# A change to a kernel

A Trainium2 kernel in Tile. Each change is traced through the code before it is run; then its result is given, and at the end why.

## The inputs

From the reference program:

~~~python
D_MODEL = 1024
BATCH = 1
SEQ = 512
DEPTH = 1
D_MIX = D_MODEL
D_LRU = D_MIX // 2
LRU_BLOCKS = 8
LRU_BLOCK = D_LRU // LRU_BLOCKS
CONV_WIDTH = 4
LRU_C = 8.0
N_HEADS = 8
N_KV_HEADS = 2
GQA_GROUP = N_HEADS // N_KV_HEADS
HEAD_DIM = (D_MIX - D_LRU) // N_HEADS
D_ATTN = N_HEADS * HEAD_DIM
WINDOW = 128
BLOCK_Q = 128
D_FF = 2816
RMS_EPS = 1e-6
D_IN = 2 * D_LRU + (N_HEADS + 2 * N_KV_HEADS) * HEAD_DIM
MASK_VALUE = -1e30
kernel_name = "hybrid_rglru_swa_sink_macaron"
_drawn_inputs = setup_inputs
def setup_inputs(seed: int = 0) -> dict:
    key = jax.random.key(seed)
    ks = jax.random.split(key, 32)
    f32 = jnp.float32
    def nrm(k, shape, scale):
        return jax.random.normal(k, shape, f32) * scale
    def gain(k, n):
        return 1.0 + 0.05 * jax.random.normal(k, (DEPTH, n), f32)
    u = jax.random.uniform(ks[13], (DEPTH, D_LRU), f32, 0.9, 0.999)
    return {
        "x": jax.random.normal(ks[0], (BATCH, SEQ, D_MODEL), f32),
        "ffn1_pre_g": gain(ks[1], D_MODEL),
        "ffn1_w_gu": nrm(ks[2], (DEPTH, D_MODEL, 2 * D_FF), D_MODEL ** -0.5),
        "ffn1_w_down": nrm(ks[3], (DEPTH, D_FF, D_MODEL), D_FF ** -0.5),
        "ffn1_post_g": gain(ks[4], D_MODEL),
        "mix_pre_g": gain(ks[5], D_MODEL),
        "w_in": nrm(ks[6], (DEPTH, D_MODEL, D_IN), D_MODEL ** -0.5),
        "conv_w": nrm(ks[7], (DEPTH, CONV_WIDTH, D_LRU), CONV_WIDTH ** -0.5),
        "conv_b": nrm(ks[8], (DEPTH, D_LRU), 0.01),
        "w_rg": nrm(ks[9], (DEPTH, LRU_BLOCKS, LRU_BLOCK, LRU_BLOCK), LRU_BLOCK ** -0.5),
        "b_rg": nrm(ks[10], (DEPTH, D_LRU), 0.01),
        "w_ig": nrm(ks[11], (DEPTH, LRU_BLOCKS, LRU_BLOCK, LRU_BLOCK), LRU_BLOCK ** -0.5),
        "b_ig": nrm(ks[12], (DEPTH, D_LRU), 0.01),
        "lru_lambda": jnp.log(u) - jnp.log1p(-u),
        "sinks": nrm(ks[14], (DEPTH, N_HEADS), 1.0),
        "g_lru_out": gain(ks[15], D_LRU),
        "g_attn_out": gain(ks[16], D_ATTN),
        "w_o": nrm(ks[17], (DEPTH, D_MIX, D_MODEL), D_MIX ** -0.5),
        "mix_post_g": gain(ks[18], D_MODEL),
        "ffn2_pre_g": gain(ks[19], D_MODEL),
        "ffn2_w_gu": nrm(ks[20], (DEPTH, D_MODEL, 2 * D_FF), D_MODEL ** -0.5),
        "ffn2_w_down": nrm(ks[21], (DEPTH, D_FF, D_MODEL), D_FF ** -0.5),
        "ffn2_post_g": gain(ks[22], D_MODEL),
    }
def setup_inputs(seed=0):
    import zlib
    import numpy as np
    out = dict(_drawn_inputs(seed))
    spreads = {}
    factors = {'conv_b': 2.778, 'b_rg': 39.638, 'b_ig': 28.127, 'ffn2_post_g': 3.582}
    for name, (base, spread) in spreads.items():
        noise = np.random.default_rng([zlib.crc32(name.encode()), seed]).standard_normal(out[name].shape)
        drawn = base * np.exp(spread * noise) if base else spread * noise
        out[name] = __import__('jax').numpy.asarray(drawn.astype(out[name].dtype))
    for name, factor in factors.items():
        out[name] = (out[name] * factor).astype(out[name].dtype)
    return out
~~~

## The kernel

This version passes the check below. Parts that the changes do not touch are left out, as marked.

~~~python
from contextlib import ExitStack
import concourse.bass as bass
import concourse.tile as tile
from concourse import mybir
from concourse.masks import make_identity
from concourse._compat import with_exitstack
F32 = mybir.dt.float32
F32R = mybir.dt.float32r
U8 = mybir.dt.uint8
AF = mybir.ActivationFunctionType
ALU = mybir.AluOpType
AX = mybir.AxisListType
P = 128
T = 512
NB = T // P
D = 1024
KD = D // P
F = 2816
FC = F // P
# ... lines 20 to 26 left out
NW = 8
# ... lines 28 to 34 left out
AHEAD = 4
# ... lines 36 to 41 left out
class Weights:
    def __init__(self):
        self.raws, self.tiles, self.left, self.units = [], {}, [], []
        self.loaded = self.rounded = self.split = self.taken = 0
        self.ready, self.todo, self.owed = {}, [], []
    def raw(self, load):
        self.raws.append(load)
        self.left.append(0)
        return len(self.raws) - 1
    def unit(self, raw, cast, low, pre=None):
        self.units.append((raw, cast, low, pre))
# ... lines 53 to 56 left out
    def load_one(self):
        if self.loaded < len(self.raws):
            self.tiles[self.loaded] = self.raws[self.loaded]()
            self.loaded += 1
    def round(self):
        if self.rounded < len(self.units):
# ... lines 63 to 65 left out
            self.ready[self.rounded] = cast(self.tiles[raw])
            self.rounded += 1
    def fill(self, n, early=False):
        while self.split < min(self.taken + n, len(self.units)):
            if self.rounded == self.split:
                self.round()
            raw, _, low, _ = self.units[self.split]
            low(self.tiles[raw], *self.ready[self.split])
            self.split += 1
            self.left[raw] -= 1
            if not self.left[raw]:
                if self.owed:
                    self.owed.pop(0)()
                else:
                    self.load()
            if early and self.rounded == self.split:
                self.round()
    def later(self, n, fn, *args):
        self.todo.append((self.taken + n, fn, args))
    def take(self, ahead=AHEAD):
        self.fill(1 + ahead, ahead >= AHEAD)
        self.taken += 1
        todo, self.todo = self.todo, []
        for i, fn, args in todo:
            if i <= self.taken:
                fn(*args)
            else:
                self.todo.append((i, fn, args))
        return self.ready.pop(self.taken - 1)
@with_exitstack
def tile_layer(ctx: ExitStack, tc: tile.TileContext, out: bass.AP, **ins: bass.AP):
    nc = tc.nc
    pe, dve, act, pool, sync = nc.tensor, nc.vector, nc.scalar, nc.gpsimd, nc.sync
    const = ctx.enter_context(tc.tile_pool(name="const", bufs=1))
    big = ctx.enter_context(tc.tile_pool(name="big", bufs=1))
    wpool = ctx.enter_context(tc.tile_pool(name="wpool", bufs=1))
    tmp = ctx.enter_context(tc.tile_pool(name="tmp", bufs=2))
    small = ctx.enter_context(tc.tile_pool(name="small", bufs=4))
    psum = ctx.enter_context(tc.tile_pool(name="psum", bufs=8, space=bass.MemoryType.PSUM))
    hbm = ctx.enter_context(tc.tile_pool(name="hbm", bufs=1, space=bass.MemoryType.DRAM))
    E = mybir.EngineType
    ctx.enter_context(tc.manual_schedule(engines={E.PE, E.DVE, E.Activation, E.Pool, E.SP}))
    ALL = slice(0, T)
    HALF = [slice(0, T // 2), slice(T // 2, T)]
    HALF_D = [slice(0, T), slice(T, D)]
    def bank(name):
        return psum.tile([P, T], F32, tag="bank", name=name)
    def t2k(name, dt=F32):
        return big.tile([P, T], dt, tag="t2k", name=name, bufs=NT2K)
    spare = []
# ... lines 116 to 121 stand in the diff
        return tmp.tile([P, w], dt, tag="w", name=name, bufs=NW)
    W = Weights()
    w1, w2, w_in, w_o = ins["ffn1_w_gu"], ins["ffn2_w_gu"], ins["w_in"], ins["w_o"]
    def load_raw(srcs, nk, w, name):
        raw = wpool.tile([P, nk * w], F32, tag="raw", name=f"raw_{name}", bufs=NRAW).rearrange("p (k c) -> p k c", k=nk)
        o = 0
        for src in srcs:
            n = src.shape[1]
# ... lines 130 to 143 left out
    def w_tiles(nk, c, name):
        return (wpool.tile([P, nk, c], F32R, tag="whi", name=f"whi_{name}", bufs=NWS),
                wpool.tile([P, nk, c], F32R, tag="wlo", name=f"wlo_{name}", bufs=NWS))
    def add_unit(r, part, nk, c, name, low=dve):
        def two(t, like):
            return t.rearrange("p k (i d) -> p k i d", i=2) if len(like.shape) == 4 else t
        def cast(raw):
            x, (hi, lo) = part(raw), w_tiles(nk, c, name)
            for ks in shared.parts if low is shared else [slice(0, nk)]:
                act.copy(two(hi, x)[:, ks], x[:, ks])
            return hi, lo
        def take_low(raw, hi, lo):
            x = part(raw)
            low.tensor_sub(two(lo, x), x, two(hi.bitcast(F32), x))
# ... lines 158 to 169 left out
    def add_quad(w_gu, f, name):
        half = slice(0, D // 2), slice(D // 2, D)
        srcs = [[w_gu[0, ks, o + f * P:o + (f + 2) * P] for o in (0, F)] for ks in half]
        rx, ry = (W.raw(lambda i=i: load_raw(srcs[i], 4, 4 * P, f"{name}{'xy'[i]}{f}_")) for i in range(2))
        gate, up = slice(0, 2 * P), slice(2 * P, 4 * P)
        a, c, b, d = (rx, gate), (rx, up), (ry, gate), (ry, up)
        def of(block):
            return W.tiles[block[0]][:, :, block[1]]
        def unit(block, n, pre=None):
            def cast(raw):
                assert ry < W.loaded
                hi, lo = w_tiles(4, 2 * P, f"{name}{n}{f}_")
                act.copy(hi, of(block))
                return hi, lo
            def low(raw, hi, lo):
                dve.tensor_sub(lo, of(block), hi.bitcast(F32))
            W.unit(block[0], cast, low, pre)
        def combine(fn, o, x, y):
            return lambda: fn(of(o), of(x), of(y))
        unit(a, "p")
        unit(c, "q", combine(dve.tensor_sub, c, a, c))
        unit(c, "r", combine(dve.tensor_sub, c, d, c))
        unit(b, "s", combine(dve.tensor_add, a, c, a))
        unit(a, "t", combine(dve.tensor_sub, b, b, c))
        unit(d, "u")
        unit(b, "v")
    def add_octo(w_gu, f, name):
        def srcs(half, q):
            r = half * (D // 2) + q * 2 * P
            return [w_gu[0, r:r + 2 * P, o + f * P:o + (f + 4) * P] for o in (0, F)]
        rx, ry = ([W.raw(lambda half=half, q=q: load_raw(srcs(half, q), 2, 8 * P, f"{name}{'xy'[half]}{f}{q}_")) for q in range(2)] for half in range(2))
        gate, up = slice(0, T), slice(T, 2 * T)
        def of(block):
            return W.tiles[block[0]][:, :, block[1]]
        def unit(block, n, pre=None):
            def cast(raw):
                hi, lo = w_tiles(2, T, f"{name}{n}{f}_")
                act.copy(hi, of(block))
                return hi, lo
            def low(raw, hi, lo):
                dve.tensor_sub(lo, of(block), hi.bitcast(F32))
            W.unit(block[0], cast, low, pre)
        def combine(fn, o, x, y):
            def run():
                assert max(o[0], x[0], y[0]) < W.loaded
                fn(of(o), of(x), of(y))
            return run
        blocks = [((x, gate), (x, up), (y, gate), (y, up)) for x, y in zip(rx, ry)]
        for i, n in enumerate("pqrstuv"):
            for a, c, b, d in blocks:
                unit((a, c, c, b, a, d, b)[i], n, {
                    "q": combine(dve.tensor_sub, c, a, c), "r": combine(dve.tensor_sub, c, d, c),
                    "s": combine(dve.tensor_add, a, c, a), "t": combine(dve.tensor_sub, b, b, c)}.get(n))
    def add_seven_down(wd, f, name):
        rx, ry = (W.raw(lambda i=i: load_raw([wd[0, (f + k) * P:(f + k + 2) * P, HALF_D[i]] for k in (0, 2)], 2, D, f"{name}{'yx'[i]}d{f}_")) for i in (1, 0))
        first, second = HALF_D
        b11, b21, b12, b22 = (ry, first), (ry, second), (rx, first), (rx, second)
        def of(block):
            return W.tiles[block[0]][:, :, block[1]]
# ... lines 229 to 236 left out
        def combine(fn, o, x, y):
            def run():
                assert max(o[0], x[0], y[0]) < W.loaded
                fn(of(o), of(x), of(y))
# ... lines 241 to 246 left out
        unit(b21, "u")
        unit(b11, "v")
    for add in add_pair([w1[0, :, o + P:o + 2 * P] for o in (0, F)], KD, "second", (dve, pool)):
        add()
    GROUPS1 = [(0, 4), (4, 8), (8, 12), (12, 16), (16, 22)]
    for g, (f0, f1) in enumerate(GROUPS1):
        if g == 0:
# ... lines 254 to 265 stand in the diff
    O2 = 2 * C
    O3 = O2 + C
    for c in (0, 2):
        for add in add_cols(w_in, c, KD, "xl", 0, (dve, shared if c else dve)):
            add()
    for add in add_pair([w_in[0, :, O3:O3 + 2 * P]], KD, "kv"):
        add()
    def add_q(j0):
# ... lines 274 to 286 left out
    def add_down(f, n, dh):
        r = W.raw(lambda: load_raw([ins["ffn2_w_down"][0, f * P:(f + n) * P, dh * T:(dh + 1) * T]], n, T, f"bd{f}{dh}"))
        for i in range(0, n, 2):
            add_unit(r, lambda raw, i=i: raw[:, i:i + 2, :], 2, T, f"bd{f + i}{dh}")
    for f0, f1 in GROUPS2:
        for f in range(f0, f1, 2):
            (add_gate_up if f < CLASSIC2 else add_quad)(w2, f, "b")
        if SEVEN_DOWN2[0] <= f0 < SEVEN_DOWN2[1]:
            add_seven_down(ins["ffn2_w_down"], f0, "b")
        elif f1 < FC:
            for dh in range(2):
                for f in range(f0, f1, 4):
                    add_down(f, min(4, f1 - f), dh)
        else:
            for f in range(f0, f1, 4):
                for dh in range(2):
                    add_down(f, min(4, f1 - f), dh)
# ... lines 304 to 306 left out
    xn = [[t2k(f"xn{b}{hf}") for hf in range(2)] for b in range(NB)]
    rows_t = t2k("rows")
    g1rows = rows_t[:KD, P:2 * P]
    first_raw = {}
    def load_x(half, hf):
        for b in (2 * half, 2 * half + 1):
            sync.dma_start(xn[b][hf], ins["x"][0, b * P:(b + 1) * P, hf * T:(hf + 1) * T])
    for i in range(2):
        load_x(0, i)
        for o in (0, F):
            r = first_raw[o, i] = t2k(f"first{o}{i}").rearrange("p (k c) -> p k c", k=4)
            sync.dma_start(r, w1[0, i * T:(i + 1) * T, o:o + P].rearrange("(k p) c -> p k c", p=P))
# ... lines 319 to 365 left out
    def product(w, xs, sl=ALL, name="", hooks=()):
# ... lines 367 to 388 left out
    class InvRms:
        def __init__(self, accs, mean, half, name, eps=eps):
            self.accs, self.mean, self.half, self.name, self.eps = accs, mean, half, name, eps
        def stats(self):
            self.ps = ps = bank(f"rms_{self.name}")
            for i in range(2):
                b = 2 * self.half + i
# ... lines 396 to 410 left out
    def stream():
        xs = [wpool.tile([P, 4 * T], F32, tag="raw", name=f"xT{i}", bufs=NRAW) for i in range(2)]
        return xs, [x[:, c * T:(c + 1) * T] for x in xs for c in range(4)]
    x_tiles, xT = stream()
    xT_hbm = [hbm.tile([P, 4 * T], F32, name=f"xT_hbm{i}") for i in range(2)]
    def x_parts(name):
        return [(t2k(f"xh_{name}{c}", F32R), t2k(f"xl_{name}{c}", F32R)) for c in range(KD)]
# ... lines 418 to 421 left out
    class Next:
        def __init__(self, name, pre=None, gain=None, dealt=False):
# ... lines 424 to 427 left out
            self.acc = tmp.tile([P, T], F32, tag="acc", name=f"acc_n{name}", bufs=3)
            self.rms = [InvRms([self.acc], mean_d, h, f"n{name}{h}") for h in range(2)]
            self.R = None
# ... lines 431 to 434 left out
        def sum_squares(self, h):
            sl = HALF[h]
            for c in range(KD):
                if c == 0:
                    act.activation(self.acc[:, sl], xT[c][:, sl], AF.Square)
                else:
                    sq = square(xT[c][:, sl], sl, f"n{self.name}{c}{h}")
                    (dve if h else pool).tensor_add(self.acc[:, sl], self.acc[:, sl], sq)
# ... lines 443 to 445 left out
        def spread(self):
            if self.R is None:
                self.R = big.tile([P, T], F32, tag="R", name=f"R_{self.name}")
                for h in range(2):
                    act.copy(self.R[:, HALF[h]], self.rms[h].spread())
        def sums(self, k):
# ... lines 452 to 460 left out
            for x, c in ((xa, k), (xb, k + 4)):
                dve.scalar_tensor_tensor(x.rearrange("p (b t) -> p b t", b=NB) if self.dealt else x, dealt(xT[c]), self.gain(c), dealt(self.R), op0=ALU.mult, op1=ALU.mult)
# ... lines 463 to 470 left out
        def lows(self, k):
# ... lines 472 to 475 left out
            for s, h, x, names in zip(("b2", "t13", "t24"), highs, xs, (("b21", "b22"), ("t1", "t3"), ("t2", "t4"))):
                lo = t2k(f"{s}l_{n}", F32R)
# ... lines 478 to 480 left out
    class Residual:
        def __init__(self, name, gain):
            self.name, self.gain, self.two = name, gain, False
            self.ys = [None] * KD
            self.acc, self.acc2 = (tmp.tile([P, T], F32, tag="acc", name=f"acc{i}_{name}", bufs=3) for i in "ab")
            self.rms = [InvRms([self.acc2], mean_d, h, f"{name}{h}") for h in range(2)]
        def chunk(self, c, ps, part=None, eng=pool, first=None):
            if part is not None:
                (dve.tensor_sub if c >= KD // 2 else dve.tensor_add)(part, ps, part)
            else:
                part = t2k(f"y_{self.name}{c}")
                dve.tensor_copy(part, ps)
            self.ys[c] = part
            self.two = self.two or eng is not pool
            acc = self.acc if eng is pool else self.acc2
            if (c == 0) if first is None else first:
                act.activation(acc, part, AF.Square)
            else:
                eng.tensor_add(acc, acc, square(part, ALL, f"{self.name}{c}"))
        def late(self, c, ps, part, h):
            sl = HALF[h]
            if part is not None:
                self.ys[c] = part
                (dve.tensor_sub if c >= KD // 2 else dve.tensor_add)(part[:, sl], ps[:, sl], part[:, sl])
            else:
                if self.ys[c] is None:
                    self.ys[c] = t2k(f"y_{self.name}{c}")
# ... lines 508 to 510 left out
        def late_add(self, h, first):
            sl = HALF[h]
            if first and not self.two:
                dve.tensor_add(self.acc2[:, sl], self.acc[:, sl], self.sq)
                return
            if first:
                dve.tensor_add(self.acc2[:, sl], self.acc2[:, sl], self.acc[:, sl])
# ... lines 518 to 524 left out
    def boundary(res, late, xs, parts, nxt, name):
# ... lines 526 to 531 left out
        def steps(ks, h, bc):
# ... lines 533 to 541 left out
        def spread_a():
            spread(0)
            steps((0, 1), 0, bcs[0])
# ... lines 545 to 568 left out
        ws = [W.take(0) for _ in range(4)]
        banks = [bank(f"{name}n{i}") for i in range(4)]
# ... lines 571 to 582 left out
        for k in range(0, KD, 2):
            steps((k, k + 1), 1, bcs[1])
# ... lines 585 to 594 left out
    class Hidden:
        def __init__(self, name, nxt):
            self.name, self.nxt, self.hs, self.g, self.u = name, nxt, {}, {}, {}
        def gate(self, f, pg):
            gs = self.g[f] = wt(f"gs{self.name}{f}")
            dve.tensor_mul(gs, pg, self.nxt.R)
            act.activation(gs, gs, AF.Silu)
        def up(self, f, pu):
            us = self.u[f] = wt(f"us{self.name}{f}")
            dve.tensor_mul(us, pu, self.nxt.R)
        def both(self, f, eng):
            eng.tensor_mul(self.u[f], self.u[f], self.g.pop(f))
        def split(self, f):
            us, n = self.u.pop(f), f"{self.name}{f}"
            hh, hl = t2k(f"hh{n}", F32R), t2k(f"hl{n}", F32R)
            act.copy(hh, us)
            dve.tensor_sub(hl, us, hh.bitcast(F32))
            self.hs[f] = (hh, hl)
        def high(self, name, x):
            hh = t2k(f"hh{name}", F32R)
            act.copy(hh, x)
            self.forms[name] = hh, x
        def low(self, name):
            hh, x = self.forms[name]
            hl = t2k(f"hl{name}", F32R)
            dve.tensor_sub(hl, x, hh.bitcast(F32))
            self.forms[name] = hh, hl
        def form(self, name, x):
            self.high(name, x)
            self.low(name)
        def seven_left(self, f, x, second):
            self.blocks[second, 0] = x
            self.form("a12" if second else "a11", x)
        def seven_right(self, f, x, second):
            self.blocks[second, 1] = x
            a11, a21 = self.blocks[0, 0], self.blocks[0, 1]
            if not second:
                s3 = wt(f"s3{self.name}{f}")
                dve.tensor_sub(s3, a11, a21)
                self.form("s3", s3)
                return
            a12, a22 = self.blocks[1, 0], x
            s1, s2, s4 = (wt(f"{s}{self.name}{f}") for s in ("s1", "s2", "s4"))
            dve.tensor_sub(s1, a22, a21)
            dve.scalar_tensor_tensor(s2, s1, -1.0, a11, op0=ALU.mult, op1=ALU.subtract)
            for name, y in (("a22", a22), ("s1", s1), ("s2", s2)):
                W.later(1, self.high, name, y)
            def last_sum():
                dve.scalar_tensor_tensor(s4, s2, -1.0, a12, op0=ALU.mult, op1=ALU.subtract)
# ... lines 644 to 653 stand in the diff
                    o, js = b[:, HALF[j]], slice(j * P, (j + 1) * P)
                    for k in range(4):
                        xh, xl = self.nxt.t[form, k]
                        for i, (w, x) in enumerate(((hi, xh), (hi, xl), (lo, xh))):
                            pe.matmul(o, w[:, k, js], x, start=first and i + j + k == 0, stop=k == 3 and i == 2, skip_group_check=True)
            def low_parts(x, h):
                if seven_down:
                    (self.seven_right if h else self.seven_left)(f, x, last)
# ... lines 662 to 666 left out
                for j in range(2):
                    act.copy(own(hs[j][0]), like(x[:, HALF[j]]))
                for j in range(2):
                    hh, hl = hs[j]
                    dve.tensor_sub(own(hl), like(x[:, HALF[j]]), own(hh.bitcast(F32)))
            def last_half():
                dve.tensor_mul(g1, g1, u4)
            A, D, B = (bank(f"{s}{n}") for s in "adb")
            p1, p7, u4 = (wt(f"{s}{n}") for s in ("p1", "p7", "u4"))
# ... lines 676 to 681 stand in the diff
            seven(A, "t2", False)
            act.copy(u2, A)
            beside(2)
            seven(B, "b21", False)
            W.later(1, act.activation, p1, B, AF.Silu)
            beside(3)
            seven(A, "t1", False)
            act.copy(u4, A)
            beside(4)
            W.later(1, dve.tensor_add, u4, p7, u4)
            seven(D, "t4", False)
            dve.tensor_add(u2, u2, D)
            dve.tensor_mul(u2, p1, u2)
            W.later(1, low_parts, u2, 0)
# ... lines 696 to 701 stand in the diff
            else:
                W.later(1, last_half)
                W.later(2, low_parts, g1, 1)
            if not seven_down:
                for j in range(2):
                    self.hs[f + j] = hs[j]
        def octo(self, f, beside):
            n = f"{self.name}{f}"
            def did(i):
                for fn in beside.get(i, ()):
                    fn()
            h_hbm = hbm.tile([4 * P, T], F32, name=f"h_{n}")
            def seven(b, form, first, i):
                for q in range(2):
                    hi, lo = W.take()
                    for tb in range(2):
                        blk = slice(tb * P, (tb + 1) * P)
                        for k in range(2):
                            xh, xl = self.nxt.t[form, 2 * q + k]
                            for j, (x, w) in enumerate(((xh, hi), (xl, hi), (xh, lo))):
                                pe.matmul(b[tb], x[:, blk], w[:, k, :], start=first and q + k + j == 0, stop=q + k == 2 and j == 2, skip_group_check=True)
                    did(i + q / 2)
            def each(fn, *args):
                for xs in zip(*args):
                    fn(*xs)
            def turned(xs, h):
                for tb, x in enumerate(xs):
                    dve.transpose(z.rearrange("p (j n b) -> p b j n", n=32, b=NB)[:, 2 * h + tb], x.rearrange("p (j n) -> p j n", n=32))
                def put():
                    for i in range(4):
                        sync.dma_start(h_hbm[:, i * P:(i + 1) * P].rearrange("(j a) n -> a j n", a=32), z[32 * i:32 * (i + 1)].rearrange("p (j n) -> p j n", n=P))
                if h:
                    W.later(1, put)
            def pair(make, name):
                return [make(f"{name}{n}{tb}") for tb in range(2)]
# ... lines 737 to 743 stand in the diff
            seven(A, "b11", True, 0)
            each(act.copy, B, A)
            seven(Dd, "t3", True, 1)
            each(act.copy, p7, Dd)
            seven(A, "t2", False, 2)
            each(act.copy, u2, A)
            seven(B, "b21", False, 3)
# ... lines 751 to 753 left out
            W.later(1, each, add, u4, p7)
            seven(Dd, "t4", False, 5)
            each(add, u2, Dd)
            each(mul, u2, p1)
            W.later(1, turned, u2, 0)
            seven(A, "b22", False, 6)
            each(silu, g1, A)
# ... lines 761 to 767 stand in the diff
                for s in range(2):
                    for h in range(2):
                        x[s, h] = z[:, (2 * s + h) * T:(2 * s + h + 1) * T]
                        sync.dma_start(x[s, h].rearrange("p (j n) -> p j n", j=2), h_hbm[2 * s * P:2 * (s + 1) * P, HALF[h]].rearrange("(j p) n -> p j n", p=P))
# ... lines 772 to 784 stand in the diff
            def beside(i):
                for fn, k in extra.get(i, ()):
                    fn(k)
            for f in range(2, n):
                pg = product(W.take(ahead), xs, name=f"pg{self.name}{f}", hooks={4: nxt.stats} if f == 2 and nxt.R is None else {})
                if f == 2:
                    nxt.spread()
                    for i in range(2):
# ... lines 793 to 796 left out
                    beside(f)
                    for i in range(2):
                        self.split(i)
                else:
                    self.split(f - 1)
                self.gate(f, pg)
                if f > 2:
                    beside(f)
                pu = product(W.take(ahead), xs, name=f"pu{self.name}{f}")
                self.up(f, pu)
                self.both(f, pool if f < n - 1 else dve)
                if f == n - 1:
# ... lines 809 to 834 stand in the diff
            if hid.steps:
                hid.steps.pop(0)()
            for i in range(2 if form != "a11" else 0):
                st = t2k("stage")
                act.copy(st, banks[i])
                for half, dh in blocks:
                    o = part(half, dh, i)
                    pool.dma_start(o, st.rearrange("p (a b) -> p a b", a=2) if len(o.shape) == 3 else st, accum_op=ALU.add)
    n1 = Next("a", gain=lambda c: g1[:, c:c + 1], dealt=True)
    ssx = const.tile([P, 2 * NB], F32, name="ssx")
    g1 = const.tile([P, KD], F32, name="g1")
    def turn_early():
        tp = [bank(f"xtp{c}0") for c in (0, 2)]
        for i in range(2):
            for cc in range(4):
# ... lines 850 to 859 left out
    def turned_high(h, c, tp, eng=act):
        for j in range(2):
            x, g = n1.xs[c + j], g1[:, c + j:c + j + 1]
            if eng is act:
# ... lines 864 to 866 left out
    def turned_low(h, c, tp):
        for j in range(2):
            x_low(n1.xs[c + j], tp[:, HALF[j]], g1[:, c + j:c + j + 1], HALF[h])
# ... lines 870 to 872 left out
    ws = [w_tiles(KD, P, f"first{i}") for i in range(2)]
# ... lines 874 to 877 left out
        hi, lo, raw = piece(j, i)
        act.copy(hi, raw)
    def first_lo(j, i, eng=dve):
        hi, lo, raw = piece(j, i)
        eng.tensor_sub(lo, raw, hi.bitcast(F32))
    class InvRmsX(InvRms):
        def early(self):
            b = 4 * self.half
# ... lines 886 to 900 left out
    dve.tensor_copy(g1, g1_ps[:, :KD])
    spin(6)
    banks = [bank(f"a_first{i}") for i in range(4)]
    def passes(js, ks, part=0, xpart=0, stop=False):
        for j in js:
            for k in ks:
                pe.matmul(banks[j][:, HALF[0]], ws[j][part][:, k, :], n1.xs[k][xpart][:, HALF[0]],
                          start=k == 0 and part == xpart, stop=stop and k == KD - 1)
# ... lines 909 to 934 left out
    ws += [W.take(0) for _ in range(2)]
# ... lines 936 to 964 left out
    def decay_factor():
        lam = colrange("lru_lambda")
        def s4(name):
            return const.tile([P, KC], F32, name=name)
        nabs = s4("nabs")
        dve.tensor_scalar(nabs, lam, -1.0, None, op0=ALU.mult)
        dve.tensor_tensor(nabs, nabs, lam, op=ALU.min)
        z = s4("z")
        act.activation(z, nabs, AF.Exp)
        s = s4("s")
        dve.tensor_scalar(s, z, 2.0, None, op0=ALU.add)
        dve.reciprocal(s, s)
        dve.tensor_mul(s, s, z)
        s2 = s4("s2")
        dve.tensor_mul(s2, s, s)
        q = s4("q")
        dve.tensor_scalar(q, s2, 1.0 / 15, None, op0=ALU.mult)
        for n in (13, 11, 9, 7, 5, 3):
            dve.scalar_tensor_tensor(q, q, 1.0 / n, s2, op0=ALU.add, op1=ALU.mult)
        dve.scalar_tensor_tensor(q, q, 1.0, s, op0=ALU.add, op1=ALU.mult)
        ka = s4("ka")
        dve.tensor_scalar(ka, lam, 0.0, LRU_C, op0=ALU.min, op1=ALU.mult)
        dve.scalar_tensor_tensor(ka, q, -2.0 * LRU_C, ka, op0=ALU.mult, op1=ALU.add)
        nka = s4("nka")
        dve.tensor_scalar(nka, ka, -1.0, None, op0=ALU.mult)
        return ka, nka
    gw, home = {}, []
    v4 = lambda t: t.rearrange("p (a b) -> p a b", a=NB)
    up8 = t2k("up8", U8).rearrange("p (a b) -> p a b", a=NB)
    up8f = up8.rearrange("p a b -> p (a b)")
    def load_gates():
        for nm in ("w_rg", "w_ig"):
            t = t2k(f"bd_{nm}").rearrange("p (a b) -> p a b", a=KC)
            pool.memset(t, 0.0)
            src = ins[nm][0].rearrange("(c j) i o -> j i c o", j=2)
            for j in range(2):
                sync.dma_start(t[j * HD:(j + 1) * HD, :, j * HD:(j + 1) * HD], src[j])
            gw[nm] = t
    def split_gates():
        tiles = fours("gates", F32R)
        for nm, w in gw.items():
            hi, lo = (tiles.pop().rearrange("p (a b) -> p a b", a=KC) for _ in range(2))
            act.copy(hi, w)
            pool.tensor_sub(lo, w, hi.bitcast(F32))
            gw[nm] = hi, lo
    def masks():
        home.append(wide("home"))
# ... lines 1012 to 1018 left out
    hid = Hidden("a", n1)
    in_hbm = [hbm.tile([P, 2, 2, T // 2], F32, name=f"yp_a{i}") for i in range(KD // 2)]
    def in_halves(t):
        return t.rearrange("p (a b) -> p a b", a=2)
    def by_channels(banks, w, h, first):
        (hi, lo), (hh, hl_) = w, h
        for m in range(4):
            o, ms = banks[m // 2][:, HALF[m % 2]], slice(m * P, (m + 1) * P)
            for k in range(2):
                js = HALF[k]
                for i, (a, x) in enumerate(((hi, hh), (hi, hl_), (lo, hh))):
                    pe.matmul(o, a[:, k, ms], x[:, js], start=first and i + k + m % 2 == 0, stop=k == 1 and i == 2, skip_group_check=True)
    def lend(tiles):
        for x, h in zip(tiles, xT_hbm):
            pool.dma_start(h, x)
    def give_back():
        tiles, xT[:] = stream()
        for x, h in zip(tiles, xT_hbm):
            pool.dma_start(x, h)
        return tiles
    parts = [None] * KD
# ... lines 1040 to 1054 stand in the diff
        if f1 == FC:
            res = Residual("r1", lambda c: half_g[:, c:c + 1])
            for c in range(5):
                parts[c] = t2k(f"yp_a{c}")
                sync.dma_start(in_halves(parts[c]), in_hbm[c // 2][:, :, c % 2])
        for c in range(KD):
            if f1 == FC and c == 0:
                load_gates()
            if f1 == FC and c == 0:
                neg = masks()
            if f1 == FC and c == 1:
                for i in range(5, KD):
                    parts[i] = t2k(f"yp_a{i}")
                    sync.dma_start(in_halves(parts[i]), in_hbm[i // 2][:, :, i % 2])
            if f1 == FC and c == 1:
                preload(AF.Sqrt)
                x_tiles[:] = give_back()
            if f1 == FC and c == 3:
                split_gates()
            if f1 == FC and c >= KD - LATE:
                late.append((c, W.take(0)))
                W.fill(3)
                continue
            if c == 0:
                two = [W.take(), W.take()]
                pair_banks = [bank(f"ya{g}{i}") for i in range(2)]
                for k, x in enumerate(xs):
                    for w, b in zip(two, pair_banks):
                        mm3(b, w, k, x, k == 0, k == len(xs) - 1)
            b = pair_banks[c] if c < 2 else product(W.take(), xs, name=f"ya{g}{c}")
            if g == 0 and c in (0, 1, 3, 4):
                (n1.sums if c in (0, 3) else n1.lows)(2 + c // 3)
            if g == 0:
                st = t2k("stage")
                act.activation(st, b, AF.Copy, scale=-1.0 if c >= KD // 2 else 1.0)
                pool.dma_start(in_hbm[c // 2][:, :, c % 2], in_halves(st))
                if c == 4:
                    lend(x_tiles)
                    W.load(2)
            else:
                res.chunk(c, b, parts[c])
    mx = Next("mx", "mix_pre_g")
    xl_banks = boundary(res, late, xs, parts, mx, "a")
    def in_product(name, hooks=(), ahead=AHEAD):
        return product(W.take(ahead), mx.xs, name=name, hooks=hooks)
    def scaled(t, b):
        dve.tensor_mul(t, b, R)
        return t
    xcs, th, rs_, us_ = [], [], [], []
    def conv_in(ci, b):
        xp = wt(f"xp{ci}", T + 4)
        dve.memset(xp[:, :4], 0.0)
        dve.tensor_mul(xp[:, 4:], b, R)
        return xp
    def conv(c0, xps):
        for j in range(2):
            ci = c0 + j
            xcs.append(t2k(f"xc{ci}"))
# ... lines 1113 to 1117 left out
    def lru_gates(ci):
        pr, pi = bank(f"rg{ci}"), bank(f"ig{ci}")
        for ps, nm in ((pr, "w_rg"), (pi, "w_ig")):
            mm3(ps, gw[nm], ci, xc_parts[ci], True, True)
        r = t2k(f"r{ci}")
# ... lines 1123 to 1127 left out
        t = t2k(f"th{ci}")
        act.activation(t, r, AF.Tanh, scale=nka[:, ci:ci + 1])
        rs_.append(r)
        us_.append(u)
        th.append(t)
# ... lines 1133 to 1141 left out
    R = mx.R
    xps = [conv_in(ci, b) for ci, b in enumerate(xl_banks)]
    k0, q0 = home[0][:, :P], home[0][:, T:2 * T]
    def in_parts(b, first, name, low=dve):
        x = scaled(wt(name), b)
        dve.tensor_copy(first, x[:, :P])
        if name == "qT3":
            spare.extend(fours("attn", F32R))
            xh, xl = spare.pop(), spare.pop()
        else:
            xh, xl = t2k(f"{name}h", F32R), t2k(f"{name}l", F32R)
# ... lines 1153 to 1162 left out
    for j in range(4):
# ... lines 1164 to 1167 left out
        qT.append(in_parts(b, q0[:, j * P:(j + 1) * P], f"qT{j}", deferred if j == 3 else dve))
# ... lines 1169 to 1177 left out
    todo = []
    def later(i, fn, *args):
        todo.append((i, fn, args))
    def run_due(i):
        nonlocal todo
        due, todo = [t for t in todo if t[0] <= i], [t for t in todo if t[0] > i]
        for _, fn, args in due:
            fn(*args)
# ... lines 1186 to 1193 left out
    def gelu_d(ci):
        G = t2k(f"G{ci}")
        dve.scalar_tensor_tensor(G, gqs[ci], 1.0, gts[ci], op0=ALU.add, op1=ALU.mult)
        Gs[ci] = G
    def fill_steps():
        for ci in range(KC):
            w = W.take(2)
# ... lines 1201 to 1205 left out
            if ci < KC - 1:
                for d, fn in enumerate((gelu_a, gelu_b, gelu_c, gelu_d)[:4 if ci < 2 else 1]):
                    later(now + d, fn, *((ci, b) if d == 0 else (ci,)))
# ... lines 1209 to 1212 left out
    steps = fill_steps()
    def pump(n):
        for _ in range(n):
            next(steps, None)
# ... lines 1217 to 1227 left out
    hl = us_
    def scan(ci):
        dve.tensor_tensor_scan(hl[ci], rs_[ci], us_[ci], initial=0.0, op0=ALU.mult, op1=ALU.add)
# ... lines 1231 to 1254 left out
    def scores(b, n):
# ... lines 1256 to 1271 left out
        nm = small.tile([P, 4], F32, tag="nm", name=f"nm{b}{n}")
        dve.scalar_tensor_tensor(nm, mx_, -scale, nsink[:, 4 * n:4 * n + 4], op0=ALU.mult, op1=ALU.min)
        es = small.tile([P, 4], F32, tag="es", name=f"es{b}{n}")
        dve.tensor_add(es, nm, sinks[:, 4 * n:4 * n + 4])
        unit[b, n] = heads, nm, es
    def exps(b, n):
        heads, nm, es = unit[b, n]
        dsum = small.tile([P, 4], F32, tag="dsum", name=f"dsum{b}{n}")
        sc = wt(f"sc{b}{n}")
        for j in range(4):
            hs = slice(j * P, (j + 1) * P)
# ... lines 1283 to 1288 left out
    def turn_p(b, n):
        p = unit[b, n]
        pt = bank(f"pt{b}{n}")
        for j in range(4):
            hs = slice(j * P, (j + 1) * P)
# ... lines 1294 to 1302 left out
    def values(b, n):
# ... lines 1304 to 1307 left out
        for j in range(4):
            hs = slice(j * P, (j + 1) * P)
# ... lines 1310 to 1397 left out
    accl = tmp.tile([P, T], F32, tag="acc", name="acc_lru", bufs=3)
# ... lines 1399 to 1404 left out
        dve.scalar_tensor_tensor(hl[ci], gqs[ci], 1.0, hl[ci], op0=ALU.add, op1=ALU.mult)
    for ci in (0, 2, 1, 3):
        pool.tensor_mul(hl[ci], hl[ci], Gs[ci] if ci in Gs else gts[ci])
# ... lines 1408 to 1424 left out
    ws, banks = [], []
# ... lines 1426 to 1455 left out
    banks = boundary(res, late, ysp, None, n2, "m")
    hid = Hidden("b", n2)
    def mm3_out(ps, h, tb, w, k, cs, start, stop):
        (hh, hl_), (hi, lo) = h, w
# ... lines 1460 to 1472 left out
        (hi, lo), (hh, hl_) = w, h
# ... lines 1474 to 1479 left out
    for g, (f0, f1) in enumerate(GROUPS2[:-1]):
# ... lines 1481 to 1486 left out
        hs = hid.classic(f1, banks, {2.5: turns[:2], 3: turns[2:4], 3.5: [(n2.sums, 0)], 4: [(n2.lows, 0)] + turns[4:6], 4.5: [(n2.sums, 1)], 5: [(n2.lows, 1)] + turns[6:]}, AHEAD - 1)
        for dh in range(2):
# ... lines 1489 to 1496 left out
            for tb in range(NB):
                st = t2k("stage")
                act.activation(st, ybanks[tb], AF.Copy, scale=-1.0 if dh else 1.0)
                pool.dma_start(parts[tb, dh], st)
    f0, f1 = GROUPS2[-1]
    in_hbm, parts = parts, {}
    for tb in range(NB):
        for dh in range(2):
            parts[tb, dh] = t2k(f"yp_b{tb}{dh}")
            pool.dma_start(parts[tb, dh], in_hbm[tb, dh])
    hs = hid.chunks(f0, f1, ahead=5)
    x_rows = []
    for i in range(2):
        x = wpool.tile([P, 2 * D], F32, tag="raw", name=f"x_rows{i}", bufs=NRAW)
# ... lines 1511 to 1515 left out
    for dh in range(2):
# ... lines 1517 to 1525 left out
    for tb in range(NB):
        end = tb == NB - 1
        pieces = [(0, 0, T)] + ([(1, 0, T // 2), (1, T // 2, T)] if end else [(1, 0, T)])
        banks = [bank(f"ybl{tb}{i}") for i in range(len(pieces))]
        steps = [(i, f) for i in range(len(pieces)) for f in range(f0, f1)]
        if tb == 0:
            steps = [(i, f) for fs in (range(f0, f0 + 4), range(f0 + 4, f1)) for i in range(2) for f in fs]
        last = []
        ss = small.tile([P, 3], F32, tag="ss3", name=f"ss_b{tb}")
        tot = small.tile([P, 1], F32, tag="tot", name=f"tot_b{tb}")
        for i, f in steps:
            dh, c0, c1 = pieces[i]
# ... lines 1538 to 1556 left out
        for i, (dh, c0, c1) in enumerate(pieces):
# ... lines 1558 to 1582 left out
~~~

## The check

Each version is built for the chip and then run in the instruction-level simulator with its race detector on. The run must end, and the outputs must be finite and agree with the reference within bounds. A version can fail by a data race, a semaphore race, a deadlock, NaN or inf, wrong values, a read of memory that it has not written, or a refusal by the build. The simulator fills memory that was never written with NaN and refuses most reads of bytes that still belong to an earlier tile. Tile gives a tile its slot at its first write; tiles of one tag take their slots in the order in which the code first writes them, while other ready work may be reordered; a deadlock over slots is found when the kernel is built.

## Change 1, to the kernel above

~~~diff
--- before.py
+++ after.py
@@ -116,6 +116,8 @@
     def fours(name, dt):
         t = big.tile([P, NB * T], dt, tag="z", name=name, bufs=2)
         return [t[:, i * T:(i + 1) * T] for i in range(NB)]
+    def acc_tile(name):
+        return tmp.tile([P, T], F32, tag="acc", name=name, bufs=3)
     def wide(name):
         return big.tile([P, NB * T], F32, tag="z", name=name, bufs=2)
     def wt(name, w=T, dt=F32):
@@ -254,12 +256,13 @@
             for f in range(2, f1, 2):
                 add_gate_up(w1, f, "a")
         else:
-            add_octo(w1, f0, "a")
+            (add_octo if f1 < FC else add_quad)(w1, f0, "a")
             if g > 1:
                 add_seven_down(ins["ffn1_w_down"], GROUPS1[g - 1][0], "a")
             if f1 < FC:
                 continue
-            add_quad(w1, f0 + 4, "a")
+            for f in range(f0 + 2, f1, 2):
+                add_quad(w1, f, "a")
         for c in range(0, KD, 2):
             for add in add_cols(ins["ffn1_w_down"], c, f1 - f0, f"ad{g}", f0):
                 add()
@@ -644,10 +647,10 @@
                 self.high("s4", s4)
                 self.low("s1")
             self.steps = [lambda: self.low("s2"), last_sum, lambda: self.low("s4"), lambda: self.low("a22")]
-        def quad(self, f, last, ahead, seven_down=False, beside=lambda i: None):
+        def quad(self, f, last, ahead, seven_down=False, beside=lambda i: None, tiles=None):
             n = f"{self.name}{f}"
             l, r = HALF
-            hs = None if seven_down else [(t2k(f"hh{n}{j}", F32R), t2k(f"hl{n}{j}", F32R)) for j in range(2)]
+            hs = None if seven_down else [(tiles.pop(), tiles.pop()) if tiles else (t2k(f"hh{n}{j}", F32R), t2k(f"hl{n}{j}", F32R)) for j in range(2)]
             def seven(b, form, first, ahead=AHEAD):
                 hi, lo = W.take(ahead)
                 for j in range(2):
@@ -676,6 +679,7 @@
             u2, g1 = ((t2k if seven_down else wt)(f"{s}{n}") for s in ("u2", "g1"))
             seven(A, "b11", True)
             act.copy(B, A)
+            beside(0)
             seven(D, "t3", True)
             act.copy(p7, D)
             beside(1)
@@ -696,6 +700,7 @@
             beside(5)
             seven(A, "b22", False, ahead)
             act.activation(g1, A, AF.Silu)
+            beside(6)
             if last:
                 last_half()
                 low_parts(g1, 1)
@@ -737,7 +742,8 @@
             z = wide(f"z{n}")
             A, Dd, B = (pair(bank, s) for s in "adb")
             p1, p7, u4 = (pair(wt, s) for s in ("p1", "p7", "u4"))
-            u2, g1 = pair(lambda nm: tmp.tile([P, T], F32, tag="acc", name=nm, bufs=3), "u2"), pair(t2k, "g1")
+            u2 = pair(acc_tile, "u2")
+            g1 = [acc_tile(f"g1{n}0"), big.tile([P, T], F32, tag="R", name=f"g1{n}1")]
             silu = lambda o, x: act.activation(o, x, AF.Silu)
             add = lambda o, x: dve.tensor_add(o, o, x)
             mul = lambda o, x: dve.tensor_mul(o, o, x)
@@ -761,7 +767,7 @@
             W.later(1, each, mul, g1, u4)
             W.later(1, turned, g1, 1)
             return h_hbm
-        def seven_forms_of(self, f, h_hbm):
+        def seven_forms_of(self, f, h_hbm, two):
             x = {}
             def fetch():
                 z = wide(f"hx{self.name}{f}")
@@ -772,13 +778,12 @@
             def begin():
                 self.forms, self.blocks = {}, {}
                 self.seven_left(f, x[0, 0], 0)
-            return {2: [fetch], 3.5: [begin], 4.5: [lambda: self.seven_right(f, x[0, 1], 0)], 5: [lambda: self.seven_left(f, x[1, 0], 1)],
-                    5.5: [lambda: self.seven_right(f, x[1, 1], 1)], 6: [lambda: self.steps.pop(0)()]}
-        def fetched(self, f, h_hbm):
-            for c in range(f, f + 4):
-                x = t2k(f"hx{self.name}{c}")
-                sync.dma_start(x, h_hbm[(c - f) * P:(c - f + 1) * P])
-                self.u[c] = x
+            right = [lambda: self.seven_right(f, x[0, 1], 0)]
+            second = [lambda: self.seven_left(f, x[1, 0], 1)], [lambda: self.seven_right(f, x[1, 1], 1)]
+            step = [lambda: self.steps.pop(0)()]
+            if two:
+                return {0: [fetch], 3: [begin], 4: right + second[0], 5: second[1], 6: step}
+            return {1: [fetch], 3.5: [begin], 4.5: right, 5: second[0], 5.5: second[1], 6: step}
         def classic(self, n, banks, extra, ahead=AHEAD):
             xs, nxt = self.nxt.xs, self.nxt
             extra = dict(extra)
@@ -809,26 +814,21 @@
                     self.split(f)
                 beside(f + 0.5)
             return [self.hs.pop(f) for f in range(n)]
-        def chunks(self, f0, f1, ahead=AHEAD):
+        def chunks(self, f0, f1, first=None, ahead=AHEAD):
             for f in range(f0, f1, 2):
                 self.quad(f, f == f1 - 2, ahead if f == f1 - 2 else AHEAD)
-            return [self.hs.pop(f) for f in range(f0, f1)]
-        def last_chunks(self, f, h_hbm, extra):
-            self.fetched(f, h_hbm)
-            todo = list(range(f, f + 4))
-            self.quad(f + 4, True, AHEAD, beside=lambda i: (extra.get(i, lambda: None)(), self.split(todo.pop(0)) if i > 1 else None))
-            return [self.hs.pop(c) for c in range(f, f + 6)]
+            return [self.hs.pop(f) for f in range(f0 if first is None else first, f1)]
         def seven_forms(self, f):
             self.forms, self.blocks = {}, {}
             for i in (0, 1):
                 self.quad(f + 2 * i, i, AHEAD, True)
             return self.forms
-    def seven_down(hid, f, one, part, forms=None):
+    def seven_down(hid, f, one, part, forms=None, ahead=AHEAD):
         forms = forms or hid.seven_forms(f)
         A, B, Dd, E_ = ([bank(f"y{s}{hid.name}{f}{i}") for i in range(2)] for s in "abde")
         for banks, form, blocks in ((A, "a11", []), (Dd, "s3", [(1, 1)]), (B, "a12", [(0, 0)]), (A, "s2", [(1, 0)]),
                                     (E_, "s4", [(0, 1)]), (Dd, "a22", [(1, 0)]), (A, "s1", [(1, 1), (0, 1)])):
-            one(banks, W.take(), forms[form], form in ("a11", "s3", "s4"))
+            one(banks, W.take(ahead if form == "a11" else AHEAD), forms[form], form in ("a11", "s3", "s4"))
             if form == "a11":
                 for i in range(2):
                     act.copy(B[i], A[i])
@@ -1040,15 +1040,19 @@
     late, h_hbm, decay = [], {}, []
     for g, (f0, f1) in enumerate(GROUPS1):
         if g:
-            h_hbm[f0] = hid.octo(f0, hid.seven_forms_of(before, h_hbm[before]) if g > 1 else {2: [lambda: decay.append(decay_factor())]})
+            beside = hid.seven_forms_of(before, h_hbm[before], f1 == FC) if g > 1 else {2: [lambda: decay.append(decay_factor())]}
+            if f1 < FC:
+                h_hbm[f0] = hid.octo(f0, beside)
+            else:
+                hid.quad(f0, False, AHEAD, beside=lambda i: [fn() for fn in beside.get(i, ())], tiles=fours(f"h{f0}", F32R))
             if g > 1:
-                seven_down(hid, before, by_channels, lambda half, dh, i: in_hbm[2 * dh + i][:, half], hid.forms)
+                seven_down(hid, before, by_channels, lambda half, dh, i: in_hbm[2 * dh + i][:, half], hid.forms, AHEAD - 1)
             if f1 == FC:
                 W.owed = [lambda: None] * 2
             before = f0
             if f1 < FC:
                 continue
-            xs = hid.last_chunks(f0, h_hbm[f0], {})
+            xs = hid.chunks(f0 + 2, f1, f0)
             ka, nka = decay[0]
         else:
             xs = hid.classic(f1, banks, {})
~~~

### Trace

**Step 1, hunks in order.**
- `acc_tile`: helper for `tmp` tag "acc", 3 slots of [128,512] F32.
- Weight stream, group (16,22): quad 16, seven-down 12, quads 18 and 20, replacing octo 16, seven-down 12, quad 20.
- `quad`: optional `tiles` for `hs`; new calls `beside(0)` and `beside(6)`.
- `octo`: `u2` stays in "acc"; `g1` moves from "t2k" to one "acc" tile and the single-slot tag "R".
- `seven_forms_of`: two schedules; `fetched` and `last_chunks` go.
- `chunks`: `first` argument. `seven_down`: `ahead` for its first take.
- Group loop: group 4 runs `quad(16, ..., tiles=fours("h16", F32R))`, tag "z", `bufs=2`.

**Step 2, weight order.** The loop consumes quad 16 (7 units), seven-down 12 (7), quads 18 and 20 (14), then columns. The list appends `add_quad(w1, 16)`, `add_seven_down(..., 12)`, then `range(18, 22, 2)`. They agree. Raw count is 2+2+2+2 = 8, against 4+2+2 = 8 before, each of 2048 floats a partition. `W.owed` now swallows the frees of quad 18's two raws rather than quad 20's. Octo's `combine` needs four raws loaded together, so quad 20's pair is already loaded at that moment and `assert ry < W.loaded` holds. Closed.

**Step 3, tag "acc".** Does octo's third tile starve? `n1.acc` is not needed from octo 4 on. Octo 4 then writes `u2[0]`, `u2[1]`, `g1[0]`: three slots. `turned(u2, 0)` ends the first two inside the octo; `turned(g1, 1)` ends the third at the first take of octo 8, whose `u2` is written only after "t2". Octo 12's is ended by the seven-down takes before quad 16. `Residual` starts later. Enough slots.

**Step 4, tag "R".** Is `n1.R` still wanted when `g1[1]` takes its slot? Readers are `gate`/`up` in `classic` and `sums`, the last called at `g == 0`, `c == 3`. Quad and octo use `self.nxt.t` and never name `R`. `mx.R` comes after octo 12 has turned its `g1`. No stale reader appears.

**Step 5, fetch before put?** `put` is queued from inside `turned`, one further take on. In quad 16 `beside(0)` follows a single take, so a directly preceding octo would not have stored h12 yet. Between them, however, group 3 runs `seven_down(hid, 8, ...)`, seven takes, so `put` has been issued. Between octo 4 and octo 8 no seven-down stands; there `turned` runs at take 1, `put` at take 2, and the fetch at key 1 follows take 3. Closed by `did(i + q / 2)`.

**Step 6, seven-form steps in quad 16.** `second[1]` at 5 queues `high` for a22, s1, s2 one take ahead; the "b22" take runs them; `beside(6)` then runs `low("s2")`. The form exists. Three steps remain for `seven_down`, as before. Tag "w" first writes are p7, u2, p1, u4, s3, s1, s2, g1, and later s4: nine over eight slots. p7 dies at the "t4" take and s3 after its low part, so s4 finds room.

**Step 7, `tiles`.** `fours` gives four slices; j=0 pops two, the list is still true, j=1 pops two. `low_parts(g1, 1)` for quad 16 runs at the second seven-down take. `chunks(18, 22, 16)` pops hs 16 to 21; all six pairs exist. The type is F32R, as with the "t2k" pairs.

**Step 8, how long h16 holds its "z" slot.** All four slices belong to one tile, so its release waits for every reader. `xs` holds entries 16 and 17, which every product c=0..7 reads; chunks at `c >= KD - LATE` are read only in `boundary(res, late, xs, parts, mx, "a")`. So h16 is live until the last late matmul.

**Step 9, who else wants "z" meanwhile?** hx12 is released after `low("a22")` in seven-down 12. At c=0 `masks()` runs `home.append(wide("home"))`; its further lines are left out, but it returns `neg`, and `home[0]` later also holds `k0` and `q0`. If the masks are written into it, home takes hx12's slot and stays through attention. At c=3 `split_gates()` calls `fours("gates", F32R)`, and `act.copy(hi, w)` is the first write. Both slots are then home and h16. Previously z16 and hx12 had both been released here, so two sufficed; now three tiles overlap.

**Step 10, does the wait resolve?** ScalarE's queue is strict FIFO, and `manual_schedule` keeps code order, so everything on ScalarE after the gates copy waits for h16's release. Casts for c=3..7 were issued by the c=2 take (five units plus one early round), so those weights can be ready. The next unit's cast lies behind the gates copy. With late chunks, `W.fill(3)` after c=7 makes `low.tensor_sub` on VectorE wait for that cast, holding `res.late` behind it. The late matmuls come half by half (`late(c, ps, part, h)`), with statistics fed by squares and `late_add`. If PE issues half 0's statistics before half 1's matmuls, PE waits for VectorE and ScalarE, ScalarE waits for h16, and h16 waits for PE. That interior of `boundary` is left out, so the last link is inferred.

**Step 11, correction to step 9.** If the masks live elsewhere and home is first written by `k0`/`q0` after the boundary, gates takes hx12's slot and no cycle exists. The name and place of `home.append` inside `masks` favour the write at c=0.

**Step 12, weighing.** Arithmetic, weight order, "acc", "R" and the h12 round trip close. The remaining fault is slot demand on "z": h16, home and gates against `bufs=2`, with h16's release behind PE work that needs the stalled ScalarE. The forecast is a deadlock found at build, with a pass as the alternative if the hidden lines write home late.

Verdict before the run: it deadlocks (chance of passing: 40 in 100).

### Result

The version deadlocked.

~~~text
DeadlockException: Deadlock detected!
Tile gates_3591 (needed by I-3592, InstTensorCopy from kernel.py::1007) is waiting for a slot of tag 'z' of pool 'big' (bufs=2); all of that tag's slots are held by h16_2481, home_3493.
Tile raw_q0_3796 (needed by I-3797, InstDMACopy from kernel.py::132) is waiting for a slot of tag 'raw' of pool 'wpool' (bufs=5); all of that tag's slots are held by raw_kv_3653, raw_xl0__3504, raw_xl2__3597, xT0_3556, xT1_3557.
If the tiles on a line above must be live at the same time, raise bufs= for their tag or give some of them another tag.
  line 1583, in kernel: with _tile.TileContext(nc) as tc:
~~~

## Trying a fix

Step 9 found this: h16_2481 and home_3493 hold tag "z", `bufs=2`, and gates_3591 is the third tile. The "raw" line, raw_q0_3796 waiting, likely follows through ScalarE's stalled casts. Quad 16's parts need slots outside "z", which quads 18 and 20 already take from "t2k".

~~~diff
--- before.py
+++ after.py
@@ -1045,5 +1045,5 @@
                 h_hbm[f0] = hid.octo(f0, beside)
             else:
-                hid.quad(f0, False, AHEAD, beside=lambda i: [fn() for fn in beside.get(i, ())], tiles=fours(f"h{f0}", F32R))
+                hid.quad(f0, False, AHEAD, beside=lambda i: [fn() for fn in beside.get(i, ())])
             if g > 1:
                 seven_down(hid, before, by_channels, lambda half, dh, i: in_hbm[2 * dh + i][:, half], hid.forms, AHEAD - 1)
~~~

Home and gates alone then want "z", as before the change. Quad 16 puts four more tiles on "t2k" beside about ten to twelve seven-down form tiles, while octo's two `g1` tiles have left it. The last group of the second layer half holds eight `yp_b` parts and eight hidden parts beside its forms. In the column loop the total is twelve, as before. The hidden `NT2K` and the forms' count remain the risk. Chance of passing: 77 in 100.

The patched version deadlocked.

~~~text
DeadlockException: Deadlock detected!
Tile raw_ay20__2832 (needed by I-2833, InstDMACopy from kernel.py::132) is waiting for a slot of tag 'raw' of pool 'wpool' (bufs=5); all of that tag's slots are held by raw_ax18__2494, raw_ax20__2785, raw_axd12__2254, raw_ay18__2560, raw_ayd12__2301.
Tile hhs2_2715 (needed by I-2716, InstTensorCopy from kernel.py::618) is waiting for a slot of tag 't2k' of pool 'big' (bufs=38); all of that tag's slots are held by b11_a0_489, b11_a1_562, b11_a2_809, b11_a3_880, b2h_a0_490, b2h_a1_563, b2h_a2_810, b2h_a3_881, b2l_a0_552, b2l_a1_577, b2l_a2_827, b2l_a3_915, hha12_2661, hha160_2481, hha161_2483, hha22_2711, hhs1_2713, hhs3_2657, hla12_2663, hla160_2482, hla161_2484, hls3_2659, t13h_a0_491, t13h_a1_564, t13h_a2_811, t13h_a3_882, t13l_a0_554, t13l_a1_579, t13l_a2_829, t13l_a3_917, t24h_a0_492, t24h_a1_565, t24h_a2_812, t24h_a3_883, t24l_a0_556,  [cut]
[cut]
~~~

### A second try, on top of the first

The first try's cause was right, but its patch fell short. "t2k" has `bufs=38`. The printed holders, completed by likely t24l siblings, are 28 n1 form tiles, four h16 tiles, and a12, s3 (two each), a22 and s1 highs: 38. hhs2_2715 finds no slot, its `act.copy` stops ScalarE, and raw_ay20__2832 likely follows. The s3 product comes after `act.copy(B[i], A[i])`, queued behind, so nothing is freed, and h16 waits for the columns. Thus h16 must stay in "z". Home and h16 fill it, so gates must be first written once every h16 reader is queued: after `boundary(res, late, xs, parts, mx, "a")`, before `lru_gates`. Moving gates to "t2k" instead would crowd the mixer.

~~~diff
--- before.py
+++ after.py
@@ -1045,5 +1045,5 @@
                 h_hbm[f0] = hid.octo(f0, beside)
             else:
-                hid.quad(f0, False, AHEAD, beside=lambda i: [fn() for fn in beside.get(i, ())])
+                hid.quad(f0, False, AHEAD, beside=lambda i: [fn() for fn in beside.get(i, ())], tiles=fours(f"h{f0}", F32R))
             if g > 1:
                 seven_down(hid, before, by_channels, lambda half, dh, i: in_hbm[2 * dh + i][:, half], hid.forms, AHEAD - 1)
@@ -1074,6 +1074,4 @@
                 preload(AF.Sqrt)
                 x_tiles[:] = give_back()
-            if f1 == FC and c == 3:
-                split_gates()
             if f1 == FC and c >= KD - LATE:
                 late.append((c, W.take(0)))
@@ -1100,4 +1098,5 @@
     mx = Next("mx", "mix_pre_g")
     xl_banks = boundary(res, late, xs, parts, mx, "a")
+    split_gates()
     def in_product(name, hooks=(), ahead=AHEAD):
         return product(W.take(ahead), mx.xs, name=name, hooks=hooks)
~~~

The gates copy now follows the last h16 product in code, so its wait looks back only and "z" needs two slots at a time. The two `bd_` tiles stay in "t2k" through the boundary: with eight hidden parts, eight `y`, `up8` and sixteen likely parts of `mx.xs` that makes 35 of 38, against 37 in the passing kernel. Hidden boundary lines could hold more tiles, and a later fault could still show. Chance of passing: 80 in 100.

The patched version passed the check.

The pass confirms that "z" suffices once gates wait for h16's readers. The patch cures the fault and keeps the change; it gives up splitting the gates beside the down products. It was not run on a chip. In try 2 "nothing is freed" is too wide: hha11 and hla11 are absent from 38 full slots, so that pair had been freed, and it holds only for what stands behind the stalled copy. "must stay in "z"" overstates. The first try guessed at `NT2K`; the second at lines inside `boundary` and the mixer.

## Why change 1 failed

The rule is slots per tag: tiles of one tag live together may not outnumber its `bufs`, and a wait resolves only if the slot's last reader does not depend on work queued behind the waiting write. The code and both messages give it. Before the change octo 16 stored its result in `h_hbm`, freeing its "z" tile, and `last_chunks` made the "t2k" pairs only after seven-down 12.

On a chip. The build stops while the instructions are being ordered, so no program exists and nothing reaches a chip.

The trace in hindsight. The forecast was right. Steps 8 to 10 decided it. Step 10, "`W.fill(3)` after c=7 makes `low.tensor_sub` on VectorE wait": if chunk 3 is not late, the c=3 take already rounds the ninth unit (index 8); either way its low part is issued by `W.fill(3)` at c=5 at the latest, at the c=4 take if that chunk is not late. Step 2, "Octo's `combine` needs four raws loaded together, so quad 20's pair is already loaded": group 4's list no longer has an octo, so that reason is borrowed from the earlier groups and shows only that four raws fit. Its conclusion held all the same, since the patched version keeps that weight order and passed. The first message settles step 11's doubt: home held its slot when gates asked. The link through `boundary` rested on left-out lines, and the pass with the split moved behind it agrees with that link. The raw wait was not foreseen.

To carry over. When a tile moves to another tag so that it stays live through later products, list every later first write to that tag up to its last reader, and check whether that reader waits on the in-order engine that the new write would block. Before moving it to yet another tag, count that tag's live tiles at the same point against its `bufs`; delaying the new write past the last reader may be the safer repair.
